# A change to a kernel

A Trainium2 kernel in raw Bass for eight cores. Each change is traced through the code before it is run; then its result is given, and at the end why.

## The reference

~~~python
import math
import jax, jax.numpy as jnp
from jax import lax
import numpy as np
D_MODEL = 2048
BATCH = 8
SEQ = 2048
DEPTH = 2
BRANCH = D_MODEL
HEAD_DIM = 128
FOX_HEADS = BRANCH // HEAD_DIM
DIFF_HEADS = BRANCH // (2 * HEAD_DIM)
DIFF_VDIM = 2 * HEAD_DIM
N_MIXERS = 2
N_FOX = (DEPTH + 1) // 2
N_DIFF = DEPTH // 2
FOX_IN = 4 * BRANCH + FOX_HEADS
DIFF_IN = 4 * BRANCH
NUM_BUCKETS = 32
MAX_DISTANCE = 128
Q_BLOCK = 128
ALPHA = (2 * DEPTH) ** 0.25
BETA = (8 * DEPTH) ** -0.25
LN_EPS = 1e-5
RMS_EPS = 1e-5
kernel_name = 'hybrid_fox_diffattn_deepnorm'
def layer_norm(x, g, b):
    xf = x.astype(jnp.float32)
    mu = jnp.mean(xf, axis=-1, keepdims=True)
    xc = xf - mu
    var = jnp.mean(xc * xc, axis=-1, keepdims=True)
    y = xc * lax.rsqrt(var + LN_EPS) * g.astype(jnp.float32) + b.astype(jnp.float32)
    return y.astype(x.dtype)
def causal_mask(q0, kl):
    qpos = q0 + jnp.arange(Q_BLOCK, dtype=jnp.int32)[:, None]
    kpos = jnp.arange(kl, dtype=jnp.int32)[None, :]
    return kpos <= qpos, qpos - kpos
def t5_bucket(rel):
    n = jnp.maximum(rel, 0)
    max_exact = NUM_BUCKETS // 2
    large = max_exact + (jnp.log(jnp.maximum(n, 1).astype(jnp.float32) / max_exact)
                         / math.log(MAX_DISTANCE / max_exact)
                         * (NUM_BUCKETS - max_exact)).astype(jnp.int32)
    large = jnp.minimum(large, NUM_BUCKETS - 1)
    return jnp.where(n < max_exact, n, large)
def fox_mixer(h, w_in, b_f, w_out):
    B, S, _ = h.shape
    proj = h @ w_in
    q, k, v, z, f = jnp.split(proj, [BRANCH, 2 * BRANCH, 3 * BRANCH, 4 * BRANCH], axis=-1)
    q = q.reshape(B, S, FOX_HEADS, HEAD_DIM)
    k = k.reshape(B, S, FOX_HEADS, HEAD_DIM)
    v = v.reshape(B, S, FOX_HEADS, HEAD_DIM)
    logf = jax.nn.log_sigmoid((f + b_f).astype(jnp.float32))
    c = jnp.cumsum(logf, axis=1).transpose(0, 2, 1)
    scale = HEAD_DIM ** -0.5
    outs = []
    for i in range(S // Q_BLOCK):
        q0 = i * Q_BLOCK
        kl = q0 + Q_BLOCK
        s = jnp.einsum('bqhd,bkhd->bhqk', q[:, q0:kl], k[:, :kl],
                       preferred_element_type=jnp.float32) * scale
        s = s + c[:, :, q0:kl, None] - c[:, :, None, :kl]
        mask, _ = causal_mask(q0, kl)
        s = jnp.where(mask, s, -jnp.inf)
        p = jax.nn.softmax(s, axis=-1)
        outs.append(jnp.einsum('bhqk,bkhd->bqhd', p.astype(v.dtype), v[:, :kl]))
    o = jnp.concatenate(outs, axis=1).reshape(B, S, BRANCH)
    return (o * jax.nn.silu(z)) @ w_out
def diff_mixer(h, w_in, lam_q, lam_k, subln_g, w_out, rel_bias, layer_idx):
    B, S, _ = h.shape
    proj = h @ w_in
    q, k, v, z = jnp.split(proj, [BRANCH, 2 * BRANCH, 3 * BRANCH], axis=-1)
    q = q.reshape(B, S, DIFF_HEADS, 2, HEAD_DIM)
    k = k.reshape(B, S, DIFF_HEADS, 2, HEAD_DIM)
    v = v.reshape(B, S, DIFF_HEADS, DIFF_VDIM)
    lambda_init = 0.8 - 0.6 * math.exp(-0.3 * layer_idx)
    lq = lam_q.astype(jnp.float32)
    lk = lam_k.astype(jnp.float32)
    lam = jnp.exp(jnp.sum(lq[0] * lk[0])) - jnp.exp(jnp.sum(lq[1] * lk[1])) + lambda_init
    scale = HEAD_DIM ** -0.5
    table = rel_bias.astype(jnp.float32)
    outs = []
    for i in range(S // Q_BLOCK):
        q0 = i * Q_BLOCK
        kl = q0 + Q_BLOCK
        mask, rel = causal_mask(q0, kl)
        bias = table[t5_bucket(rel)].transpose(2, 0, 1)
        s = jnp.einsum('bqhmd,bkhmd->bhmqk', q[:, q0:kl], k[:, :kl],
                       preferred_element_type=jnp.float32) * scale
        s = s + bias[None, :, None]
        s = jnp.where(mask, s, -jnp.inf)
        p = jax.nn.softmax(s, axis=-1)
        a = p[:, :, 0] - lam * p[:, :, 1]
        outs.append(jnp.einsum('bhqk,bkhe->bqhe', a.astype(v.dtype), v[:, :kl]))
    o = jnp.concatenate(outs, axis=1).astype(jnp.float32)
    o = o * lax.rsqrt(jnp.mean(o * o, axis=-1, keepdims=True) + RMS_EPS) * subln_g.astype(jnp.float32)
    o = (o * (1.0 - lambda_init)).astype(z.dtype).reshape(B, S, BRANCH)
    return (o * jax.nn.silu(z)) @ w_out
def setup_inputs(seed: int = 0) -> dict:
    key = jax.random.key(seed)
    ks = jax.random.split(key, 13)
    f32 = jnp.float32
    x = jax.random.normal(ks[0], (BATCH, SEQ, D_MODEL), f32)
    fox_w_in = jax.random.normal(ks[1], (N_FOX, D_MODEL, FOX_IN), f32) * D_MODEL ** -0.5
    fox_b_f = jax.random.uniform(ks[2], (N_FOX, FOX_HEADS), f32, minval=1.0, maxval=6.0)
    fox_w_out = jax.random.normal(ks[3], (N_FOX, BRANCH, D_MODEL), f32) * (BRANCH ** -0.5) * BETA
    diff_w_in = jax.random.normal(ks[4], (N_DIFF, D_MODEL, DIFF_IN), f32) * D_MODEL ** -0.5
    diff_lam_q = jax.random.normal(ks[5], (N_DIFF, 2, HEAD_DIM), f32) * 0.1
    diff_lam_k = jax.random.normal(ks[6], (N_DIFF, 2, HEAD_DIM), f32) * 0.1
    diff_subln_g = 1.0 + 0.02 * jax.random.normal(ks[7], (N_DIFF, DIFF_VDIM), f32)
    diff_w_out = jax.random.normal(ks[8], (N_DIFF, BRANCH, D_MODEL), f32) * (BRANCH ** -0.5) * BETA
    rel_bias = jax.random.normal(ks[9], (NUM_BUCKETS, DIFF_HEADS), f32) * 0.5
    ln_g = 1.0 + 0.02 * jax.random.normal(ks[10], (DEPTH, D_MODEL), f32)
    ln_b = 0.02 * jax.random.normal(ks[11], (DEPTH, D_MODEL), f32)
    return {'x': x, 'fox_w_in': fox_w_in, 'fox_b_f': fox_b_f, 'fox_w_out': fox_w_out,
            'diff_w_in': diff_w_in, 'diff_lam_q': diff_lam_q, 'diff_lam_k': diff_lam_k,
            'diff_subln_g': diff_subln_g, 'diff_w_out': diff_w_out, 'rel_bias': rel_bias,
            'ln_g': ln_g, 'ln_b': ln_b}
def reference(x, fox_w_in, fox_b_f, fox_w_out, diff_w_in, diff_lam_q, diff_lam_k,
              diff_subln_g, diff_w_out, rel_bias, ln_g, ln_b):
    for i in range(DEPTH):
        j = i // N_MIXERS
        if i % N_MIXERS == 0:
            y = fox_mixer(x, fox_w_in[j], fox_b_f[j], fox_w_out[j])
        else:
            y = diff_mixer(x, diff_w_in[j], diff_lam_q[j], diff_lam_k[j], diff_subln_g[j],
                           diff_w_out[j], rel_bias, i)
        x = layer_norm(ALPHA * x + y, ln_g[i], ln_b[i])
    return x
~~~

## The kernel

This version passes the check below. Parts that the changes do not touch are left out, as marked.

~~~python
import math
from collections import deque
from contextlib import ExitStack
import numpy as np
import concourse.bass as bass
import concourse.mybir as mybir
from concourse.bass_utils import run_bass_kernel_spmd
F32 = mybir.dt.float32
BF16 = mybir.dt.bfloat16
AF = mybir.ActivationFunctionType
ALU = mybir.AluOpType
AX = mybir.AxisListType
# ... lines 13 to 19 left out
SCALE = 128 ** -0.5
# ... lines 21 to 23 left out
NH = 16
ND = 8
LA = (3, 4)
NP = 6
WSL = 14336
class Op:
    __slots__ = ("eng", "fn", "waits", "sig", "idx", "cnt", "dkey", "dval", "hkey")
    def __init__(self, eng, fn, hkey):
        self.eng, self.fn, self.waits, self.sig = eng, fn, [], False
        self.idx, self.cnt, self.dkey, self.dval, self.hkey = -1, 0, None, 0, hkey
class Prog:
# ... lines 35 to 41 left out
    def _dep(self, op, other):
# ... lines 43 to 46 left out
        op.waits.append(other)
    def _access(self, op, reads, writes):
        for (rg, lo, hi) in reads:
# ... lines 50 to 58 left out
        for (rg, lo, hi) in writes:
# ... lines 60 to 76 left out
    def op(self, eng, fn, reads=(), writes=()):
        o = Op(eng, fn, eng)
        o.idx = len(self.q[eng])
        self._access(o, reads, writes)
        self.q[eng].append(o)
        return o
    def dma(self, eng, key, fn, reads=(), writes=()):
        self.ndma += 1
        o = Op(eng, fn, "dma%d" % self.ndma)
        o.idx = len(self.q[eng])
        key = eng + "_" + key
        o.dkey = key
        self.dcnt[key] = self.dcnt.get(key, 0) + 16
        o.dval = self.dcnt[key]
        self._access(o, reads, writes)
        self.q[eng].append(o)
        return o
    def wait_all(self, eng, ops):
# ... lines 95 to 99 left out
    def emit(self):
# ... lines 101 to 109 left out
        with nc.Block() as block:
            def mk(ename):
                def body(e):
                    seen = {}
                    for o in self.q[ename]:
                        need = {}
                        for w in o.waits:
                            if w.dkey is not None:
                                k, s, v = "d:" + w.dkey, dsem[w.dkey], w.dval
                            else:
                                k, s, v = w.eng, sem[w.eng], w.cnt
# ... lines 121 to 138 left out
class Sched:
# ... lines 140 to 147 left out
    def after(self, dt, fn):
        self.n += 1
        self.d.append((self.t + dt, self.n, fn))
# ... lines 151 to 157 left out
    def merge(self, F, T, lead=0.0, tail=0.0):
# ... lines 159 to 174 left out
def build_program():
# ... lines 176 to 195 left out
    with ExitStack() as st:
        P = Prog(nc, st)
        sc = Sched()
        sb = lambda n, s, d: st.enter_context(nc.sbuf_tensor(n, s, d))
        MB = 94016
        big = {"A": sb("A", [128, 32768], BF16), "B": sb("B", [128, 32768], BF16), "M": sb("M", [128, MB // 2], BF16)}
# ... lines 202 to 204 left out
        class V:
            def __init__(self, buf, off, n, dt=BF16):
                ap = big[buf][:, off // 2:(off + n) // 2]
                self.buf, self.off, self.n, self.es = buf, off, n, 4 if dt == F32 else 2
                self.ap = ap.bitcast(F32) if dt == F32 else ap
                self.r = [(buf, off, off + n)]
            def rr(self, lo, hi):
                return [(self.buf, self.off + lo * self.es, self.off + hi * self.es)]
# ... lines 213 to 219 left out
        oS = [take(16416), take(16416)]
        oP = take(NP * 512)
        oW = take(2 * WSL)
# ... lines 223 to 227 left out
        o = {}
        def small(name, nbytes, dt=F32):
            o[name] = V("M", take(nbytes), nbytes, dt)
            return o[name]
        ident = small("ident", 256, BF16)
        tri = small("tri", 256, BF16)
# ... lines 234 to 240 stand in the diff
            v = V("M", lo_["n"], n, dt)
            lo_["n"] += n
            assert lo_["n"] <= oL + LN_
            return v
        bfb = ltab(64)
        spf = ltab(1024)
# ... lines 247 to 256 left out
        Et = [ltab(1024), ltab(1024)]
        lqk = ltab(2048)
        rst = [ltab(96) for _ in range(12)]
        ln_row = [[V("M", oX, 8192, F32), V("M", oX + 8192, 8192, F32)],
                  [V("M", oS[1], 8192, F32), V("M", oS[1] + 8192, 8192, F32)]]
        xres = [[V("M", oS[0], 8192, F32), V("M", oS[0] + 8192, 8192, F32), V("M", oW + 8192, 8192, F32)],
# ... lines 263 to 270 stand in the diff
            b = (strip * KC + kc) * 512
            return big[buf][:, b + lo:b + hi]
        def rx(buf, strip, kc0, kc1, lo=0, hi=512):
            if lo == 0 and hi == 512:
                return [(buf, (strip * KC + kc0) * 1024, (strip * KC + kc1) * 1024)]
            return [(buf, ((strip * KC + kc) * 512 + lo) * 2, ((strip * KC + kc) * 512 + hi) * 2) for kc in range(kc0, kc1)]
        def xv0(strip, kc, lo, hi):
            b = ((strip % 2) * KC + kc) * 512
            return big["AB"[strip // 2]][:, b + lo:b + hi]
        def rx0(strip, kc0, kc1, lo=0, hi=512):
            return rx("AB"[strip // 2], strip % 2, kc0, kc1, lo, hi)
# ... lines 282 to 286 left out
        def group(lhs, rhs, out, reads, b, n, chunk, done, parts=KC, first=True):
            items = []
            for k0 in range(0, KC, chunk):
# ... lines 290 to 298 left out
                items.append((chunk * mm_ns(n), fn))
            return items
        class Fox:
            def __init__(self, u):
                b = oS[u % 2]
                self.u = u
                self.q = V("M", b, 4096)
                self.k = V("M", b + 4096, 4096)
                self.v = V("M", b + 8192, 4128)
                self.z = V("M", b + 12320, 4096)
# ... lines 309 to 311 left out
        def constants(after):
# ... lines 313 to 315 left out
            P.wait_all("sp", [after])
# ... lines 317 to 334 left out
        def load_w0(u, i):
            w = wslot[i]
            P.dma("pool", "w0s%d" % i, lambda e: e.dma_start(out=runs(w.ap[:, 0:4096]), in_=w0s[u - 1, i].rearrange("c p e -> p c e")), writes=w.rr(0, 4096))
        def sum_w0(i):
            w = wslot[i]
            for out, a, b in ((4, 1, 0), (1, 3, 1), (5, 3, 4), (6, 2, 5)):
                sub1024(w, out, a, b, ALU.subtract)
# ... lines 342 to 347 left out
        def sub_v(o, a, b, n, op):
            lo, hi = n * 1024, n * 1024 + 1024
# ... lines 350 to 359 left out
        def fox_qk(u, i, tc, chunk=2):
            F = fox[u]
# ... lines 362 to 376 left out
        def gate_fox(u, b, blk, nblk, wd):
            F = fox[u]
            t = tzs[tzc["n"] % 2]
            tzc["n"] += 1
            src = pb[b][:, 0:nblk * wd].rearrange("p (b c) -> p b c", b=nblk)
# ... lines 382 to 472 left out
        def put(d, rd, b, add, shp=lambda t: t):
# ... lines 474 to 478 left out
        def wino(u, i, p):
            F, w, tm = fox[u], wslot[i], wt[0]
            W = [V("M", w.off + k * 2048, 2048) for k in range(7)]
            def gate(src, rsrc, d, rd):
                H = tm.H[wn["z"] % 2]
                wn["z"] += 1
                P.op("act", lambda e: e.activation(out=H.ap, in_=src, func=AF.Tanh, scale=0.5), reads=rsrc, writes=H.r)
                def stt():
                    P.op("dve", lambda e: e.scalar_tensor_tensor(out=d, in0=b4(H.ap), scalar=1.0, in1=b4(src), op0=ALU.add, op1=ALU.mult),
                         reads=rsrc + H.r, writes=rd)
                return stt
            def fin(c, b, add):
                st = 2 * p + (c > 20)
                if i == 0:
                    d = F.q if c % 10 == 1 else F.k
                    put(d.ap[:, st * 512:(st + 1) * 512], d.rr(st * 512, st * 512 + 512), b, add)
                elif c % 10 == 1:
                    d, rd = F.z3[:, st * 4:st * 4 + 4, :], F.z.rr(st * 512, st * 512 + 512)
                    if add is None:
                        gate(pb[b][:, :], bank(b), d, rd)()
                    else:
                        tsum(tm.Z, add, b)
                        sc.after(1200, gate(tm.Z.ap, tm.Z.r, d, rd))
                else:
                    put(F.v3[:, st * 4:st * 4 + 4, 0:128], F.v.rr(st * 516, st * 516 + 516), b, add, b4)
            return sum(wino7(W, xp[p], i == 0, tm, fin), [])
# ... lines 505 to 544 left out
        def fox_att(u, pairs):
            F = fox[u]
            bs = bsel[u % 2]
            items = []
            for I in pairs:
                ab = {}
                for j in range(2 * I + 2):
# ... lines 552 to 554 left out
                    def fn(I=I, j=j, nblk=nblk, i0=i0, w=w, ab=ab):
# ... lines 556 to 565 left out
                        P.op("act", lambda e: e.activation(out=pt.ap[:, 0:w], in_=pb[s][:, 0:w], func=AF.Exp,
                                                           bias=bs.ap[:, j * 8 + I:j * 8 + I + 1], scale=SCALE),
# ... lines 568 to 571 left out
                        def pv():
                            b = ab["b"]
                            for n in range(nblk):
                                k = i0 + n - 2 * I
                                first = (j == 0 and n == 0)
                                P.op("pe", lambda e, n=n, k=k, first=first: e.matmul(
                                    pb[b][:, k * 129:(k + 1) * 129], lhsT=pt.ap[:, n * 128:(n + 1) * 128], rhs=F.v3[:, j, :],
                                    start=first, stop=(j == 2 * I + k), skip_group_check=True),
                                    reads=pt.rr(n * 128, n * 128 + 128) + F.v.rr(j * 129, j * 129 + 129), writes=bank(b))
                            if j == 2 * I + 1:
                                fox_fin(u, I, b)
                        push(0, pv)
                    items.append((mm_ns(w) + nblk * mm_ns(129), fn))
            return items
        def fox_fin(u, I, b):
            F = fox[u]
# ... lines 588 to 593 left out
            for k in range(2):
                blk = 2 * I + k
                P.op("dve", lambda e, k=k, blk=blk: e.scalar_tensor_tensor(out=g.ap[:, k * 128:(k + 1) * 128], in0=a3[:, k, 0:128],
                                                                           scalar=r.ap[:, k:k + 1], in1=F.z3[:, blk, :], op0=ALU.mult, op1=ALU.mult),
                     reads=bank(b) + r.r + F.z.rr(blk * 128, blk * 128 + 128), writes=g.rr(k * 128, k * 128 + 128))
            if u == NH - 1 and I < 2:
                def tr():
# ... lines 601 to 608 left out
                    t = gp0[I]
                    P.op("dve", lambda e: e.tensor_copy(out=t.ap[:, 15 * 256:4096], in_=pbh[s][:, 0:256]), reads=bank(s), writes=t.rr(15 * 256, 4096))
                sc.after(3000, tr)
                return
            P.dma("sp", "g0%d" % gi, lambda e: e.dma_start(
                out=gtd[0][256 * I:256 * I + 256, u * 128:(u + 1) * 128].rearrange("(k p) c -> p k c", p=128),
                in_=g.ap.rearrange("p (k c) -> p k c", k=2)),
                reads=g.r, writes=[("g0", I * NH + u, I * NH + u + 1)])
            g_st.add((0, I, u))
            if u == NH - 2 and I == 0:
# ... lines 619 to 625 stand in the diff
            t = gp0[I]
            P.dma("sp", "gz%d_%d" % (I, c0), lambda e: e.dma_start_transpose(
                out=t.ap[:, c0 * 256:(c0 + nc_) * 256].rearrange("p (c t) -> p c t", c=nc_),
                in_=gtd[0][256 * I:256 * I + 256, c0 * 128:(c0 + nc_) * 128]),
                reads=[("g0", I * NH + c0, I * NH + c0 + nc_)], writes=t.rr(c0 * 256, (c0 + nc_) * 256))
        def load_wo(li, p4, c0=0, c1=8):
            w = wo[li][p4]
            P.dma("pool", "wo%d%d" % (p4, c0), lambda e: e.dma_start(out=runs(w.ap[:, c0 * 1024:c1 * 1024]), in_=wo_in[li][p4, c0:c1].rearrange("c p e -> p c e")),
                  writes=w.rr(c0 * 1024, c1 * 1024))
        def call(fn, *a):
            return (0.0, lambda: fn(*a))
        out_dmas = []
# ... lines 638 to 644 stand in the diff
                r = ln_row[li][i]
                P.dma(eng, "ln%d" % i, lambda e, src=src, r=r: e.dma_start(out=r.ap, in_=src[li:li + 1, :].partition_broadcast(128)), writes=r.r)
        junks = [junk, V("M", oW, 1024)]
# ... lines 648 to 654 stand in the diff
                bk = next_bank()
                def done():
                    xs_ = x.ap[:, p4 * 512:(p4 + 1) * 512]
                    rxs = x.rr(p4 * 512, (p4 + 1) * 512)
                    P.op("dve", lambda e: e.scalar_tensor_tensor(out=xs_, in0=xs_, scalar=float(ALPHA), in1=pb[bk][:, :], op0=ALU.mult, op1=ALU.add,
                                                                 accum_out=c(p4)),
                         reads=rxs + bank(bk), writes=rxs + rc(p4, p4 + 1))
                    def square():
                        P.op("act", lambda e: e.activation(out=junk.ap, in_=xs_, func=AF.Square, accum_out=c(4 + p4)),
                             reads=rxs, writes=junk.r + rc(4 + p4, 5 + p4))
                    sc.after(1200 if p4 == 3 else 2000, square)
                    if p4 == 3:
                        sc.after(2500, lambda: epi_ln(li, b))
                w = wo[li][p4]
# ... lines 669 to 671 left out
        def epi_step(li, blocks, tile, last=None):
            parts = {}
            for b in blocks:
# ... lines 675 to 677 left out
                parts[b] = epi_block(li, b, lambda kc, t=t, t2=t2, lo=lo: (t.ap[:, kc * 256 + lo:kc * 256 + lo + 128] if kc < kl else
# ... lines 679 to 682 left out
            if blocks[0] == 0:
                order = [(0, 0), (1, 0), (0, 1), (1, 1)]
                if li == 0:
                    order += [(0, 2), (1, 2), (2, 0), (2, 1), (2, 2), (0, 3), (1, 3), (2, 3)]
                else:
                    order = [(b, i) for b in blocks for i in (0, 1)] + [(b, i) for i in (2, 3) for b in blocks]
            elif li == 0 and blocks[-1] == 15:
                order = [(14, 0), (15, 0), (14, 1), (14, 2), (14, 3), (15, 1), (15, 2), (15, 3)]
# ... lines 691 to 701 stand in the diff
            P.op("dve", lambda e: e.reduce_sum(out=c(8, 2), in_=stt.ap[:, 0:8].rearrange("p (a b) -> p a b", a=2), axis=AX.X), reads=rc(0, 8), writes=rc(8, 10))
            P.op("dve", lambda e: e.tensor_single_scalar(out=c(10, 2), in_=c(8, 2), scalar=-1.0 / D, op=ALU.mult), reads=rc(8, 10), writes=rc(10, 12))
            P.op("dve", lambda e: e.tensor_tensor(out=c(12), in0=c(10), in1=c(10), op=ALU.mult), reads=rc(10, 11), writes=rc(12, 13))
            P.op("dve", lambda e: e.tensor_tensor(out=c(13), in0=c(11), in1=c(12), op=ALU.add), reads=rc(11, 13), writes=rc(13, 14))
# ... lines 706 to 717 stand in the diff
                if hi % 1024 == 0:
                    hf = hi // 1024 - 1
                    o = P.dma("sp", "xo%d_%d" % (b % 3, hf), lambda e: e.dma_start(out=dst[b * 128:(b + 1) * 128, hf * 1024:hi], in_=x.ap[:, hf * 1024:hi]),
                              reads=x.rr(hf * 1024, hi), writes=[("x1d", 2 * b + hf, 2 * b + hf + 1)] if li == 0 else [])
                    if li == 1:
                        out_dmas.append(o)
# ... lines 724 to 735 stand in the diff
            d = big["B"][:, tc * 8192:(tc + 1) * 8192].rearrange("p (c t) -> p c t", c=KC)[:, :, lo:lo + 128]
            P.dma("sp", "xt%d" % (b % 2), lambda e: e.dma_start_transpose(out=d, in_=xb.ap),
                  reads=xb.r, writes=rx("B", tc, 0, KC, lo, lo + 128))
        kbuf = [V("A", 49152, 8192), V("A", 57344, 8192)]
        qbuf, vbuf, zbuf = V("M", oS[0] + 8192, 8192), V("M", oS[0], 8192), V("M", oW + 10240, 8192)
        q3, k3 = qbuf.ap.rearrange("p (m t) -> p m t", m=2), [k.ap.rearrange("p (m t) -> p m t", m=2) for k in kbuf]
# ... lines 742 to 748 stand in the diff
                  "vs": [slot("M", oW + 18432 + 2048 * k) for k in range(3)]}
        NW = ND * 4
        wun = [[] for _ in range(NW)]
        wpend = [[] for _ in range(NW)]
        neglam = misc.ap[:, 5:6]
        r_neglam = misc.rr(5, 6)
        RING = 17408
        near = [V("M", oT, 2048, F32), V("M", lqk.off, 2048, F32)]
        sqj = V("M", oP + 2048, 512)
        dg = [V("M", oG + 1024, 512), V("M", oG + 1536, 512), V("M", oP + 2560, 512)]
        gp = [V("A", k * 8192, 8192) for k in (0, 1, 3, 4)]
        def load_w1(n, extra=None):
            s = wextra[extra].pop(0) if extra else wfree.popleft()
            q = len(wun[n])
            wun[n].append(s)
            P.dma("pool", "w1_%s%d" % (s.buf, s.off), lambda e: e.dma_start(out=s.ap, in_=w1s[n, q]), writes=s.r)
        def sum_w1(n, extra=None):
            w = wun[n]
            assert len(w) == 4
            for k in range(3):
                w.append(wextra[extra].pop(0) if extra else wfree.popleft())
            for q, (o, a, b) in enumerate(((4, 1, 0), (1, 3, 1), (5, 3, 4), (6, 2, 5))):
                wpend[n].append(lambda o=o, a=a, b=b: sub_v(w[o], w[a], w[b], 0, ALU.subtract))
                sc.after(1500 * q if n > 3 else 0, lambda: wpend[n].pop(0)() if wpend[n] else None)
# ... lines 773 to 777 left out
        def diff_setup():
            lq = V("M", lqk.off, 1024, F32)
            lk = V("M", lqk.off + 1024, 1024, F32)
            P.dma("sp", "d0", lambda e: e.dma_start(out=lq.ap, in_=lam_q.partition_broadcast(128)), writes=lq.r)
            P.dma("sp", "d1", lambda e: e.dma_start(out=lk.ap, in_=lam_k.partition_broadcast(128)), writes=lk.r)
            P.dma("sp", "d2", lambda e: e.dma_start(out=gain.ap, in_=subln_g.partition_broadcast(128)), writes=gain.r)
            P.dma("sp", "d3", lambda e: e.dma_start(out=nb31.ap, in_=rel31.partition_broadcast(128)), writes=nb31.r)
            sc.after(30000, lambda: diff_setup2(lq, lk))
        def diff_setup2(lq, lk):
            P.op("dve", lambda e: e.tensor_tensor(out=lq.ap, in0=lq.ap, in1=lk.ap, op=ALU.mult), reads=lq.r + lk.r, writes=lq.r)
# ... lines 788 to 809 left out
        def unit(u, kind, p):
# ... lines 811 to 817 left out
            def gate(src, rsrc, st, m):
                H = tm.H[wn["z"] % 2]
                wn["z"] += 1
                P.op("act", lambda e: e.activation(out=H.ap, in_=src, func=AF.Tanh, scale=0.5), reads=rsrc, writes=H.r)
                def stt():
# ... lines 823 to 869 left out
        class Blk:
# ... lines 871 to 931 left out
            def comb(self):
# ... lines 933 to 935 left out
                rc = lambda a, n=1: st.rr(a, a + n)
                if k:
                    s3 = st.ap[:, 0:10].rearrange("p (m c) -> p m c", m=2)[:, :, 4 - k:5]
                    P.op("dve", lambda e: e.reduce_sum(out=c(10, 2), in_=s3, axis=AX.X), reads=rc(4 - k, k + 1) + rc(9 - k, k + 1), writes=rc(10, 2))
                    s0, s1, r0, r1 = c(10), c(11), rc(10), rc(11)
                else:
                    s0, s1, r0, r1 = c(4), c(9), rc(4), rc(9)
# ... lines 943 to 997 left out
        def diff_fin(B):
            u, i, st = B.u, B.i, B.st
            I = i // 2
            acc = pb[B.acc][:, 0:256]
            c = lambda a, n=1: st.ap[:, a:a + n]
            rc = lambda a, n=1: st.rr(a, a + n)
# ... lines 1004 to 1006 left out
            P.op("act", lambda e: e.activation(out=sqj.ap[:, 0:256], in_=acc, func=AF.Square, accum_out=c(17)), reads=bank(B.acc), writes=sqj.r + rc(17))
            P.op("pool", lambda e: e.tensor_scalar(out=c(18), in0=c(16), scalar1=256.0 * RMS_EPS, scalar2=c(17), op0=ALU.mult, op1=ALU.add),
                 reads=rc(16, 2), writes=rc(18))
            P.op("pool", lambda e: e.tensor_tensor(out=c(19), in0=c(18), in1=nhalf.ap[:, 0:1], op=ALU.pow), reads=rc(18) + nhalf.r, writes=rc(19))
            def tr():
# ... lines 1012 to 1022 left out
                done_fin.add((u, i, "t"))
            def stage_c():
                if own.get(("z", i // 8, 0)) != u:
                    sc.after(500, stage_c)
                    return
                P.op("dve", lambda e: e.scalar_tensor_tensor(out=g.ap, in0=acc, scalar=c(19), in1=z3[:, i, :], op0=ALU.mult, op1=ALU.mult),
                     reads=bank(B.acc) + rc(19) + zbuf.rr(i * 256, i * 256 + 256), writes=g.r)
                done_fin.add((u, i))
                sc.after(1500, lambda: accs.append(B.acc))
                if u == ND - 1:
                    sc.after(2500, tr)
                    return
                P.dma("sp", "g1%d" % n, lambda e: e.dma_start(out=gtd[1][128 * i:128 * i + 128, u * 256:(u + 1) * 256], in_=g.ap),
                    reads=g.r, writes=[("g1", i * 8 + u, i * 8 + u + 1)])
                g_st.add((1, i, u))
            sc.after(3000, stage_c)
        def load_gp(I, c0, nc_):
            assert all((1, i, c // 2) in g_st for i in (2 * I, 2 * I + 1) for c in range(c0, c0 + nc_))
            t = gp[I % 4]
            P.dma("sp", "gp%d_%d" % (I % 4, c0), lambda e: e.dma_start_transpose(
                out=t.ap[:, c0 * 256:(c0 + nc_) * 256].rearrange("p (c t) -> p c t", c=nc_),
                in_=gtd[1][256 * I:256 * I + 256, c0 * 128:(c0 + nc_) * 128]),
                reads=[("g1", i * 8 + c0 // 2, i * 8 + (c0 + nc_) // 2) for i in (2 * I, 2 * I + 1)], writes=t.rr(c0 * 256, (c0 + nc_) * 256))
        PV_LAG = 10000
# ... lines 1047 to 1053 stand in the diff
                tp = sum(c for b in bl for c, _ in b.pv)
                q = p = 0.0
                for b in bl:
                    b.tp = []
                    for n, (c, f) in enumerate(b.qk):
                        self.qk.append((c, f, b, n, qa + (qb - qa) * q / tq))
                        q += c
                    for c, f in b.pv:
                        b.tp.append(pa + (pb_ - pa) * p / tp)
                        p += c
            def can_q(self):
                if not self.qk:
                    return False
                b = self.qk[0][2]
                return self.qk[0][3] != 0 or (cnt["nr"] < 2 and ring.find((b.i + 1) * 512) is not None and len(self.blocks) < NAT - 2)
            def do_q(self):
                c, f, b, n, _ = self.qk.popleft()
                if n == len(b.qk) - 1:
                    self.blocks.append(b)
                sc.run((c, f))
            def start(self, force=False):
                if not self.pv and self.blocks:
                    b = self.blocks[0]
                    if accs and b.ready is not None and (force or b.ready <= sc.t):
# ... lines 1078 to 1084 stand in the diff
                    sc.run(self.pv.popleft()[:2])
            def force(self):
                self.start(True)
                if self.pv:
                    sc.run(self.pv.popleft()[:2])
                    if self.can_q():
                        self.do_q()
                elif self.can_q():
                    self.do_q()
                else:
                    assert sc.d, (cnt, ring.live, [(b.u, b.i, b.ready) for b in self.blocks], self.qk and (self.qk[0][2].u, self.qk[0][2].i, self.qk[0][3]))
# ... lines 1096 to 1100 left out
        DT = DiffT()
        fpos = {"t": 0.0}
        def flow(F):
            for it in F:
                DT.pump(fpos["t"])
                sc.run(it)
                fpos["t"] += it[0]
        def bar_q(u, p):
            left = lambda: not any(x[2].u == u and x[2].i // 8 == p for x in DT.qk)
            DT.until(left)
        def bar_pv(u, p):
            DT.until(lambda: all((u, i) in done_pv for i in range(16) if p == 0 or i >= 8))
        def bar_fin(u, p):
            DT.until(lambda: all((u, i) in done_fin for i in range(p * 8, p * 8 + 8)))
        def finish_g(I):
            DT.until(lambda: all((ND - 1, i, "t") in done_fin for i in (2 * I, 2 * I + 1)))
# ... lines 1117 to 1125 left out
        load_w0(1, 0)
        load_w0(1, 1)
        for tc in range(4):
            gs = [fox_qk(0, 0, tc, 4), fox_qk(0, 1, tc, 4)] + [fox_vz(0, b, 4) for b in range(4 * tc, 4 * tc + 4)]
            if tc < 3:
                F = [g[c] for c in range(4) for g in gs]
            else:
                F = sum(gs, [])
            if tc == 2:
                for n, f in enumerate(sum_x(xp[0])):
                    F.insert(3 + n * 2, (0.0, f))
            if tc == 3:
                F.insert(8, (0.0, lambda: sum_w0(0)))
            sc.merge(F, [])
        pj["banks"] = [0, 1, 7]
        fox_setup()
        s1 = sum_x(xp[1])
# ... lines 1143 to 1156 stand in the diff
                        sc.after(18000, lambda: sum_w0(i))
                    F.append(call(nxt))
            else:
                F += wino(u, 0, 0) + wino(u, 1, 0) + [call(load_wo, 0, p4) for p4 in range(3)] + [call(load_wo, 0, 3, 0, 4)] + wino(u, 0, 1) + wino(u, 1, 1)
                F.insert(-8, call(load_gp0, 1, 0, 15))
                F.insert(0, call(load_wo, 0, 3, 4, 8))
            T = [call(fox_bsel, u - 1)] + fox_att(u - 1, (0, 7, 1, 6, 2, 5, 3, 4))
            if u == NH - 1:
                T += [call(fox_bsel, u)] + fox_att(u, range(3)) + [call(load_res, 0, b) for b in range(2)]
            sc.merge(F, T, lead=9000 if u == 1 else 0, tail=12000 if u == NH - 1 else 0)
        load_rows(0)
        load_res(0, 2)
        load_res(0, 3)
# ... lines 1170 to 1176 stand in the diff
                T = fox_att(NH - 1, [3, 4])
            elif n < 4:
                T = fox_att(NH - 1, [n + 4])
            if n == 1:
# ... lines 1181 to 1189 stand in the diff
                G.insert(2, [call(load_w1, 1) for q in range(4)])
            G = sum(G, [])
            if n == 7:
                for k, f in enumerate([f for k, f in enumerate(sums0) if k % 4 < 2]):
                    G.insert(16 + 5 * k, call(f))
                for k, f in enumerate([f for k, f in enumerate(sums0) if k % 4 >= 2]):
                    G.insert(len(G) if k > 4 else 64 + 5 * k, call(f))
            sc.merge(G, T)
        seq = [(0, k, 0) for k in range(3)] + [(0, k, 1) for k in range(3)] + [(0, 3, 1), (0, 3, 0)]
        for u in range(1, ND):
            for k in range(4 if u < ND - 1 else 2):
                ps = (0, 1) if u == ND - 1 or (u == ND - 2 and k == 3) else (1, 0)
                seq += [(u, k, p) for p in ps]
        seq += [(ND - 1, k, p) for p in range(2) for k in (2, 3)]
        ucost = lambda k: 56 * mm_ns(512) if k < 2 else 224 * mm_ns(128)
        at, pos = {}, 0.0
        for n, (u, k, p) in enumerate(seq):
            at[n] = pos
            pos += ucost(k)
        end = pos
        seen = {}
        nxt_load = {"n": 2, "k": 0}
        def feed(extra=None):
# ... lines 1213 to 1215 left out
            load_w1(n, extra)
# ... lines 1217 to 1222 left out
        for n, (u, k, p) in enumerate(seq):
            m = 4 * u + k
            second = seen.get(m, False)
            seen[m] = True
            if u and k == 1:
                flow([call(bar_q, u - 1, p)])
            if u and k == 2:
                flow([call(bar_pv, u - 1, p)])
            if u and k == 3:
# ... lines 1232 to 1246 stand in the diff
                    for q in range(3):
                        G.insert(8 - q, [call(f) for f in sums1[4 - 2 * q:6 - 2 * q]])
                if k == 2:
                    for q in range(5):
                        G.insert(5 - q, [call(f) for f in sums1[14 - 2 * q:16 - 2 * q]])
            if second:
                H = []
                for q, g in enumerate(G):
                    H.append(g)
                    def rel(m=m, q=q):
                        if m not in (1, 2) or PROD[PORD[q]][1] not in ((4, 5, 6) if m == 1 else range(7)):
                            wfree.append(wun[m][PROD[PORD[q]][1]])
                        x = max(m + 1, 3)
                        if m >= 2 and x < NW and len(wun[x]) == 4 and len(wfree) >= 3:
                            sum_w1(x)
                        while nxt_load["n"] < NW and len(wfree) > (3 if len(wun[x]) < 7 and nxt_load["n"] > x else 0):
                            feed()
                    H.append([call(rel)])
                G = H
            if k == 0 and u and not second:
                G.insert(0, [call(diff_E, u)])
            if (u, k, p) == (ND - 1, 1, 1):
                G.insert(0, [call(wfree.extend, [slot("A", 49152 + 2048 * q) for q in range(3)])])
            if (u, k, p) == (ND - 1, 2, 0):
                G.insert(3, [call(sum_w1, 4 * u + 3)])
            if (u, k, p) == (ND - 1, 2, 1):
                G.insert(0, [call(load_gp, 0, 0, 14), call(load_wo, 1, 0), call(load_res, 1, 0), call(load_wo, 1, 1), call(load_gp, 1, 0, 14)])
            flow(sum(G, []))
        load_res(1, 1)
        load_wo(1, 2)
        for dt, f in ((4000, call(load_res, 1, 2)), (8000, call(load_wo, 1, 3)), (10000, call(load_res, 1, 3)), (16000, call(load_rows, 1, "pool")),
                      (24000, call(load_gp, 2, 0, 14)), (34000, call(load_gp, 3, 0, 14))):
            sc.after(dt, f[1])
        late = [4, 5, 6, 7]
        def load_late(force=False):
            if not late:
                return
            if not all((ND - 1, i) in done_fin for i in range(16)):
                assert not force
                sc.after(2000, load_late)
                return
# ... lines 1288 to 1294 stand in the diff
                flow([call(finish_g, I)])
            G = epi_step(1, bl, lambda I: gp[I % 4], lambda I: h7[I])
            for I in ((4, 5), (6,), (7,))[n] if n < 3 else ():
                G.append([(0.0, lambda I=I: load_gp(I, 0, 14))])
            flow(sum(G, []))
        sc.poll(flush=True)
# ... lines 1301 to 1353 left out
_PROG = {}
def kernel(x, fox_w_in, fox_b_f, fox_w_out, diff_w_in, diff_lam_q, diff_lam_k, diff_subln_g, diff_w_out,
# ... lines 1356 to 1366 left out
    res = run_bass_kernel_spmd(_PROG["nc"], maps, core_ids=list(range(8)))
    return np.stack([r["y"] for r in res.results], axis=0).astype(np.float32)
~~~

## The check

Each version is built for the chip and then run in the instruction-level simulator with its race detector on. The run must end, and the outputs must be finite and agree with the reference within bounds. A version can fail by a data race, a semaphore race, a deadlock, NaN or inf, wrong values, a read of memory that it has not written, or a refusal by the build. The simulator fills memory that was never written with NaN and refuses most reads of bytes that still belong to an earlier tile.

## Change 1, to the kernel above

~~~diff
--- before.py
+++ after.py
@@ -234,7 +234,7 @@
         tril = small("tril", 256, BF16)
         nhalf = small("nhalf", 8)
         rin = [small("rin%d" % i, 48) for i in range(2)]
-        lnst = [small("lnst%d" % i, 64) for i in range(4)]
+        lnst = [small("lnst%d" % i, 96) for i in range(2)]
         Pt = [V("M", oP + s * 512, 512) for s in range(NP)]
         lo_ = {"n": oL}
         def ltab(n, dt=F32):
@@ -263,8 +263,8 @@
                 [V("A", 16384, 8192, F32), V("A", 40960, 8192, F32), V("M", oW + 1024, 8192, F32), V("M", oW + 18432, 8192, F32),
                  V("A", 57344, 8192, F32), V("M", oS[0] + 8192, 8192, F32), V("M", oS[0], 8192, F32), V("M", oW + 10240, 8192, F32)]]
         xbf = [V("M", oW + 16384, 4096), V("M", oW + 20480, 4096)]
-        xr3 = V("B", 24576, 8192, F32)
-        res = lambda li, b: xres[1][b % 8] if li else xr3 if b == 3 else xres[0][b % 3]
+        xr3 = {3: V("B", 24576, 8192, F32)}
+        res = lambda li, b: xres[1][b % 8] if li else xr3[b] if b in xr3 else xres[0][b % 3]
         wo = [[V("A", p4 * 16384, 16384) for p4 in range(4)],
               [V("B", p4 * 16384, 16384) for p4 in range(4)]]
         def xv(buf, strip, kc, lo, hi):
@@ -619,7 +619,7 @@
                 sc.after(6000, lambda: load_gp0(0, 0, 15))
             if u == NH - 1 and 2 <= I < 6:
                 sc.after(4000, lambda: load_gp0(I, 15, 1))
-        gp0 = [V("M", oW, 8192) if c < 0 else V("B", c * 8192, 8192) for c in (7, -1, 5, 4, 6, 7, 6, -1)]
+        gp0 = [V("M", oW, 8192) if c < 0 else V("B", c * 8192, 8192) for c in (7, -1, 5, 4, 6, 7)] + [V("M", oS[1] + 8192, 8192), V("M", oW, 8192)]
         g_st = set()
         def load_gp0(I, c0, nc_):
             assert all((0, I, c) in g_st for c in range(c0, c0 + nc_))
@@ -638,7 +638,7 @@
         def load_res(li, b, eng='sp'):
             x = res(li, b)
             src = x_in if li == 0 else x1d
-            P.dma(eng, "xr%d" % (b % 8 if li else 3 if b == 3 else b % 3), lambda e: e.dma_start(out=x.ap, in_=src[b * 128:(b + 1) * 128, :]),
+            P.dma(eng, "xr%d" % (b % 8 if li else b if b in xr3 else b % 3), lambda e: e.dma_start(out=x.ap, in_=src[b * 128:(b + 1) * 128, :]),
                   reads=[] if li == 0 else [("x1d", 2 * b, 2 * b + 2)], writes=x.r)
         def load_rows(li, eng='sp'):
             for i, src in enumerate((ln_g, ln_b)):
@@ -648,7 +648,7 @@
         def epi_block(li, b, lhs, rlhs):
             x = res(li, b)
             junk = junks[li]
-            stt = lnst[b % 4]
+            stt = lnst[b % 2]
             c = lambda k: stt.ap[:, k:k + 1]
             rc = lambda k0, k1: stt.rr(k0, k1)
             def part(p4):
@@ -691,11 +691,11 @@
             else:
                 order = [(b, i) for b in blocks for i in range(4)]
             return [parts[b](i) for b, i in order]
-        STEPS = [[[0, 1, 2], [3]], [[0, 1, 2, 3]]]
         PAIRS = [[2 * n, 2 * n + 1] for n in range(2, 8)]
+        STEPS = [[[0, 1, 2], [3]] + PAIRS, [[0, 1, 2, 3]] + PAIRS]
         def epi_ln(li, b):
             x = res(li, b)
-            stt = lnst[b % 4]
+            stt = lnst[b % 2]
             g, bb = ln_row[li]
             c = lambda k, n=1: stt.ap[:, k:k + n]
             rc = lambda k0, k1: stt.rr(k0, k1)
@@ -706,12 +706,24 @@
             P.op("pool", lambda e: e.tensor_scalar(out=c(14), in0=c(13), scalar1=-1.0, scalar2=LN_EPS, op0=ALU.mult, op1=ALU.add), reads=rc(13, 14), writes=rc(14, 15))
             P.op("pool", lambda e: e.tensor_tensor(out=c(15), in0=c(14), in1=nhalf.ap[:, 0:1], op=ALU.pow), reads=rc(14, 15) + nhalf.r, writes=rc(15, 16))
             dst = x1d if li == 0 else y_out
+            P.op("pool", lambda e: e.tensor_tensor(out=c(16), in0=c(10), in1=c(15), op=ALU.mult), reads=rc(10, 11) + rc(15, 16), writes=rc(16, 17))
             def center(lo, hi):
                 P.op("dve", lambda e: e.scalar_tensor_tensor(out=x.ap[:, lo:hi], in0=x.ap[:, lo:hi], scalar=c(10), in1=g.ap[:, lo:hi], op0=ALU.add, op1=ALU.mult),
                      reads=x.rr(lo, hi) + rc(10, 11) + g.rr(lo, hi), writes=x.rr(lo, hi))
             def scale(lo, hi):
                 P.op("dve", lambda e: e.scalar_tensor_tensor(out=x.ap[:, lo:hi], in0=x.ap[:, lo:hi], scalar=c(15), in1=bb.ap[:, lo:hi], op0=ALU.mult, op1=ALU.add),
                      reads=x.rr(lo, hi) + rc(15, 16) + bb.rr(lo, hi), writes=x.rr(lo, hi))
+                leave(lo, hi)
+            def norm(lo, hi):
+                P.op("act", lambda e: e.activation(out=x.ap[:, lo:hi], in_=x.ap[:, lo:hi], func=AF.Identity, scale=c(15), bias=c(16)),
+                     reads=x.rr(lo, hi) + rc(15, 17), writes=x.rr(lo, hi))
+            def weigh(lo, hi):
+                P.op("dve", lambda e: e.tensor_tensor(out=x.ap[:, lo:hi], in0=x.ap[:, lo:hi], in1=g.ap[:, lo:hi], op=ALU.mult),
+                     reads=x.rr(lo, hi) + g.rr(lo, hi), writes=x.rr(lo, hi))
+            def shift(lo, hi, eng):
+                P.op(eng, lambda e: e.tensor_tensor(out=x.ap[:, lo:hi], in0=x.ap[:, lo:hi], in1=bb.ap[:, lo:hi], op=ALU.add),
+                     reads=x.rr(lo, hi) + bb.rr(lo, hi), writes=x.rr(lo, hi))
+            def leave(lo, hi):
                 if li == 0:
                     xb = xbf[b % 2]
                     P.op("act", lambda e: e.activation(out=xb.ap[:, lo:hi], in_=x.ap[:, lo:hi], func=AF.Copy), reads=x.rr(lo, hi), writes=xb.rr(lo, hi))
@@ -724,12 +736,20 @@
                     elif hf == 1:
                         x1_tr(b)
                     if hf == 1 and li == 0 and 0 < b < 13:
-                        load_res(0, b + 3)
+                        sc.after(6000, lambda: load_res(0, b + 3, "act"))
                     if hf == 1 and li == 1 and b < 8:
                         sc.after(5000, lambda: load_res(1, b + 8))
             for n in range(4):
-                sc.after(500 + 900 * n, lambda n=n: center(n * 512, n * 512 + 512))
-                sc.after(4100 + 900 * n, lambda n=n: scale(n * 512, n * 512 + 512))
+                lo = n * 512
+                if li == 0 and b < 15:
+                    sc.after(500 + 900 * n, lambda lo=lo: center(lo, lo + 512))
+                    sc.after(4100 + 900 * n, lambda lo=lo: scale(lo, lo + 512))
+                    continue
+                pool = b < 15 or n in (0, 2)
+                sc.after(2200 + 900 * n, lambda lo=lo: norm(lo, lo + 512))
+                sc.after(3200 + 1000 * n, lambda lo=lo: weigh(lo, lo + 512))
+                sc.after(4200 + 1350 * n, lambda lo=lo, pool=pool: shift(lo, lo + 512, "pool" if pool else "dve"))
+                sc.after(5800 + 1350 * n, lambda lo=lo: leave(lo, lo + 512))
         def x1_tr(b):
             tc, lo = b // 4, (b % 4) * 128
             xb = xbf[b % 2]
@@ -742,7 +762,8 @@
         v3, z3 = [v.ap.rearrange("p (b c) -> p b c", b=16) for v in (vbuf, zbuf)]
         own = {}
         slot = lambda buf, o: V(buf, o, 2048)
-        wfree = deque([slot("M", oS[1] + 2048 * k) for k in range(8)] + [slot("M", oW + 24576 + 2048 * k) for k in range(2)] + [slot("M", oP)])
+        wfree = deque([slot("M", oS[1] + 2048 * k) for k in range(4)] + [slot("M", oW + 24576 + 2048 * k) for k in range(2)] + [slot("M", oP)] +
+                      [slot("M", oS[1] + 2048 * k) for k in range(4, 8)])
         h7 = [V("A", 7168, 1024), V("A", 15360, 1024), V("A", 55296, 1024), V("A", 56320, 1024),
               V("M", oW + 26624, 1024), V("M", oW + 27648, 1024), V("M", oP, 1024), V("M", oP + 1024, 1024)]
         wextra = {"q": [slot("A", 57344 + 2048 * k) for k in range(3)], "vr": [slot("M", oW + 10240 + 2048 * k) for k in range(4)],
@@ -1047,7 +1068,7 @@
         accs = deque([5, 6])
         class DiffT:
             def __init__(self):
-                self.qk, self.blocks, self.pv = deque(), deque(), deque()
+                self.qk, self.blocks, self.pv, self.tq = deque(), deque(), deque(), 0
             def add(self, u, order, qa, qb, pa, pb_):
                 bl = [Blk(u, i) for i in order]
                 tq = sum(c for b in bl for c, _ in b.qk)
@@ -1078,7 +1099,8 @@
                         self.blocks.popleft()
                         self.pv.extend((c, f, t) for (c, f), t in zip(b.pv, b.tp))
             def pump(self, pos):
-                if self.can_q() and self.qk[0][4] <= pos:
+                if self.can_q() and self.qk[0][4] <= pos and self.tq <= sc.t:
+                    self.tq = sc.t + 450 + 1.6 * self.qk[0][0]
                     self.do_q()
                 self.start()
                 if self.pv and self.pv[0][2] <= pos:
@@ -1143,14 +1165,21 @@
         ones0(1)
         for u in range(1, NH):
             F = []
-            if u < NH - 1:
+            if u == 1:
+                G = wino(1, 0, 0)
+                G.insert(len(G) - 6, call(sum_w0, 1))
+                F += G
+                G = wino(1, 1, 0)
+                for k in range(0, 16, 2):
+                    G.insert(1 + 4 * k, call(s1[k]))
+                    G.insert(2 + 4 * k, call(s1[k + 1]))
+                F += G + wino(1, 0, 1)
+                F.append((0.0, lambda: (load_w0(2, 0), sc.after(13000, lambda: sum_w0(0)))))
+                F += wino(1, 1, 1)
+                F.append((0.0, lambda: (load_w0(2, 1), sc.after(18000, lambda: sum_w0(1)))))
+            elif u < NH - 1:
                 for i in range(2):
                     G = wino(u, i, 0)
-                    if u == 1 and i == 0:
-                        for k in range(0, 16, 2):
-                            G.insert(2 + 2 * k, call(s1[k]))
-                            G.insert(3 + 2 * k, call(s1[k + 1]))
-                        G.append(call(sum_w0, 1))
                     F += G + wino(u, i, 1)
                     def nxt(u=u, i=i):
                         load_w0(u + 1, i)
@@ -1170,7 +1199,7 @@
         for I in range(2, 5):
             load_gp0(I, 0, 15)
         sums0 = sum_x(xq[0])
-        for n, bl in enumerate(STEPS[0] + PAIRS):
+        for n, bl in enumerate(STEPS[0]):
             G = epi_step(0, bl, lambda I: gp0[I])
             T = []
             if n == 0:
@@ -1181,9 +1210,9 @@
                 G.append([call(load_gp0, 5, 0, 15)])
             if n == 4:
                 T = [call(drain), call(diff_setup)]
-                G.insert(3, [(0.0, lambda: sc.after(8000, lambda: load_gp0(7, 0, 16)))])
+                G.insert(1, [call(load_gp0, 6, 0, 16)])
+                G.insert(3, [(0.0, lambda: sc.after(10000, lambda: load_gp0(7, 0, 16)))])
             if n == 5:
-                G.insert(0, [call(load_gp0, 6, 0, 16)])
                 G.insert(1, [call(load_w1, 0) for q in range(4)])
             if n == 6:
                 G.insert(1, [call(sum_w1, 0)])
@@ -1232,15 +1261,15 @@
                 flow([call(bar_fin, u - 1, p)])
             if k == 2 and second and u < ND - 1:
                 order = MIX if u < ND - 2 else P0 + P1
-                DT.add(u, order, at[n], at[n + 5] - 3000, at[n + 1] + 7000, at[n + 7] + 3000)
+                DT.add(u, order, at[n], at[n + 5] - 3000, at[n + 1] + (7000 if u < ND - 2 else 11000), at[n + 7] + 3000)
             if (u, k, p) == (ND - 1, 2, 0):
-                DT.add(u, range(8), at[n], at[n + 1] + 4000, at[n + 1] + 5000, at[n + 3])
-                DT.add(u, range(8, 16), at[n + 1] + 4000, end + 10000, at[n + 3], end + 25000)
+                DT.add(u, range(8), at[n], at[n + 1] + 8000, at[n + 2] - 3000, at[n + 3] + 6000)
+                DT.add(u, range(8, 16), at[n + 1] + 8000, end + 10000, at[n + 3] + 6000, end + 25000)
             G = unit(u, k, p)
             if u == 0 and p == 0 and k < 3:
                 if k == 0:
-                    G.insert(1, [call(sum_w1, 1, "q")])
                     G.insert(4, [call(feed, "vr") for q in range(4)])
+                    G.insert(6, [call(sum_w1, 1, "q")])
                 if k == 1:
                     G.insert(5, [call(sum_w1, 2, "vs")])
                     sums1 = sum_x(xq[1])
@@ -1288,7 +1317,7 @@
             while late:
                 load_res(1, late.pop(0))
         sc.after(30000, load_late)
-        for n, bl in enumerate(STEPS[1] + PAIRS):
+        for n, bl in enumerate(STEPS[1]):
             if n == 1:
                 flow([call(finish_g, 7), call(load_late, True)])
             for I in sorted({b // 2 for b in bl}):
~~~

### Trace

1. Diff in order.
 - `lnst`: four 64-byte tiles become two of 96 bytes, indexed `b % 2`.
 - `xr3` becomes a dict, with the same buffer and DMA key.
 - `gp0[6]` moves from B at 49152 to M at `oS[1] + 8192`, 8192 bytes. `gp0[7]` stays at `oW`.
 - `STEPS` absorbs `PAIRS`.
 - `epi_ln`: new column 16 on pool; new `norm`/`weigh`/`shift`/`leave` path for li=1 and b=15; `load_res` is delayed and issued from act.
 - `wfree` is reordered.
 - `DiffT.pump` gains a `tq` throttle.
 - Layer-0 unit 1 is reordered around `sum_w0` and the `s1` sums.
 - The loop headers now use `STEPS[...]`; `load_gp0(6)` moves from n=5 to n=4, and `load_gp0(7)` runs at +10000.
 - `DT.add` windows change, and `sum_w1(1, "q")` moves from position 1 to 6.

2. Statistics size. Columns reach 16, so 17 floats are 68 bytes, inside 96. The total for these tiles falls from 256 to 192 bytes, so space is no concern.

3. Statistics sharing. Can two live blocks use one tile? For li=0 the order is (0,0),(1,0),(0,1),(1,1),(0,2),(1,2),(2,0),(2,1),(2,2),(0,3). Blocks 0 and 2 both take `lnst[0]`. `accum_out=c(p4)` of block 2 overwrites c(0), c(1) and c(2) before block 0 reaches part 3 and `epi_ln(0)` reduces `stt.ap[:, 0:8]`. Block 0 therefore gets three parts of its sum from block 2's rows. The squares c(4..6) follow the same pattern. For li=1 the order is parts 0 and 1 of blocks 0..3, then part 2 of each, then part 3. Blocks 0 and 2 mix, and so do 1 and 3. The values stay finite, and mean and variance come from mixed rows. With rows of similar statistics the error is a few percent, so its size against the bound is not certain by itself.

4. Later pairs. Blocks 4 and 6 share a tile, but two whole blocks of matmuls separate the last use from the next write. These are in order.

5. New operands. `activation` with `scale=c(15), bias=c(16)` takes [P,1] operands in SBUF, which the Trainium skill on ScalarE allows. c(16) is written on pool from c(10)·c(15), so (x + c10)·c15 is x·c15 + c16: the algebra agrees. `shift` on pool touches SBUF only. Reads and writes are declared (`rc(15, 17)` covers both columns). `leave` is scheduled after the `shift` of its slice (5800 against 4200, same stride), and the slices are program-ordered. This closes.

6. The new home of `gp0[6]`. Who else uses M at `oS[1]+8192 .. +16384` between its load at n=4 and its last read? The steps number n=0 [0,1,2], n=1 [3], n=2 [4,5], n=3 [6,7], n=4 [8,9], n=5 [10,11], n=6 [12,13], n=7 [14,15]. Blocks 12 and 13 thus read `gp0[6]` throughout step 6.

7. `wfree` by hand, writing S0..S7 for `oS[1] + 2048*k`. It starts S0,S1,S2,S3,W24576,W26624,P,S4,S5,S6,S7.
 - n=5: `G.insert(1, [call(load_w1, 0) for q in range(4)])` pops S0..S3. `gp0[6]` begins at S4, so there is no clash.
 - n=6: `G.insert(1, [call(sum_w1, 0)])` pops three: W24576, W26624, P.
 - n=6: the next line, inside the same `if n == 6`, is `G.insert(2, [call(load_w1, 1) for q in range(4)])`. It pops S4,S5,S6,S7, which are exactly `oS[1]+8192 .. +16384`, all 8192 bytes of `gp0[6]`.

8. Does that line really belong to n=6? The hunk starting at 1181 holds nine old lines and ends with `G.insert(1, [call(sum_w1, 0)])` at 1189. The kernel prints `G.insert(2, ...)` next at the same indentation, followed by the dedented `G = sum(G, [])`. It does.

9. Position inside step 6. `epi_step` returns one list per `(b, i)`, eight in all, in order (12,0),(12,1)... After the inserts G is [(12,0)], sum_w1, load_w1(1)×4, [(12,1)], ..., [(13,3)]. Seven of the eight groups are issued after the four DMAs that write `gp0[6]`.

10. What does the dependency tracking do? `load_w1` declares `writes=s.r`, so each DMA waits for the matmuls of (12,0) already recorded. Matmuls of (12,1) onward declare reads of the tile and are recorded after the DMA, so they wait for it. Everything is ordered, and no race results. Those matmuls take layer-1 weight quarters `w1s[1, q]` as `lhsT` in place of the transposed gated attention. The bytes are written and finite.

11. Did the old code have this clash? The old order gave load 0 S0..S3, sums S4..S6, load 1 S7,W24576,W26624,P, while `gp0[6]` lay in B. No clash there. The new home together with the reorder creates it. The split at `kl` in `epi_step` has left-out lines, but columns below `kl` come from `t`, which is overwritten whole.

12. Consequence: block 12 columns 512..2047 and all of block 13 receive weights·W_out as y. Rows 1536..1791 of x1 lose their layer-0 mixer output, layer norm runs on that, and every later query in layer 1 attends to them. The error is gross on 256 rows.

13. Remaining places. `gp0[7]` at `oW` is loaded at +10000 in n=4; its range ends at oW+8192, below `xbf` at +16384. The layer-0 residual at `oW + 8192` starts where it ends. `tq` only delays issue, and `force` bypasses it. `sum_w1(1, "q")` at position 6 takes extra slots in A. No hang shows in the printed lines.

14. Weighing. The overwritten `gp0[6]` is certain on every schedule because it is in program order and tracked. The mixed statistics of blocks 0 and 1 add smaller errors. Both are ordered and finite, so the forecast is values outside the bounds.

Verdict before the run: it gives wrong values (chance of passing: 4 in 100).

### Result

The version gave wrong values.

~~~text
output 0 (8, 2048, 2048): relative error 2.312e-02 (under 2e-2 is asked for); farthest at (1, 1704, 106): 0.11286253482103348 for 0.4822833240032196
~~~

## Trying a fix

Steps 7 to 12: row 1704 is in block 13, whose `gp0[6]` slots take `load_w1(1)`; the 2.312e-02 fits. Step 3's shared statistics likely add error. The load must follow step 6's matmuls; four statistics tiles in the old 256 bytes need 16 columns, so column 14 is reused.

~~~diff
--- before.py
+++ after.py
@@ -235,5 +235,5 @@
         nhalf = small("nhalf", 8)
         rin = [small("rin%d" % i, 48) for i in range(2)]
-        lnst = [small("lnst%d" % i, 96) for i in range(2)]
+        lnst = [small("lnst%d" % i, 64) for i in range(4)]
         Pt = [V("M", oP + s * 512, 512) for s in range(NP)]
         lo_ = {"n": oL}
@@ -649,5 +649,5 @@
             x = res(li, b)
             junk = junks[li]
-            stt = lnst[b % 2]
+            stt = lnst[b % 4]
             c = lambda k: stt.ap[:, k:k + 1]
             rc = lambda k0, k1: stt.rr(k0, k1)
@@ -696,5 +696,5 @@
         def epi_ln(li, b):
             x = res(li, b)
-            stt = lnst[b % 2]
+            stt = lnst[b % 4]
             g, bb = ln_row[li]
             c = lambda k, n=1: stt.ap[:, k:k + n]
@@ -707,5 +707,5 @@
             P.op("pool", lambda e: e.tensor_tensor(out=c(15), in0=c(14), in1=nhalf.ap[:, 0:1], op=ALU.pow), reads=rc(14, 15) + nhalf.r, writes=rc(15, 16))
             dst = x1d if li == 0 else y_out
-            P.op("pool", lambda e: e.tensor_tensor(out=c(16), in0=c(10), in1=c(15), op=ALU.mult), reads=rc(10, 11) + rc(15, 16), writes=rc(16, 17))
+            P.op("pool", lambda e: e.tensor_tensor(out=c(14), in0=c(10), in1=c(15), op=ALU.mult), reads=rc(10, 11) + rc(15, 16), writes=rc(14, 15))
             def center(lo, hi):
                 P.op("dve", lambda e: e.scalar_tensor_tensor(out=x.ap[:, lo:hi], in0=x.ap[:, lo:hi], scalar=c(10), in1=g.ap[:, lo:hi], op0=ALU.add, op1=ALU.mult),
@@ -716,6 +716,6 @@
                 leave(lo, hi)
             def norm(lo, hi):
-                P.op("act", lambda e: e.activation(out=x.ap[:, lo:hi], in_=x.ap[:, lo:hi], func=AF.Identity, scale=c(15), bias=c(16)),
-                     reads=x.rr(lo, hi) + rc(15, 17), writes=x.rr(lo, hi))
+                P.op("act", lambda e: e.activation(out=x.ap[:, lo:hi], in_=x.ap[:, lo:hi], func=AF.Identity, scale=c(15), bias=c(14)),
+                     reads=x.rr(lo, hi) + rc(14, 16), writes=x.rr(lo, hi))
             def weigh(lo, hi):
                 P.op("dve", lambda e: e.tensor_tensor(out=x.ap[:, lo:hi], in0=x.ap[:, lo:hi], in1=g.ap[:, lo:hi], op=ALU.mult),
@@ -1217,5 +1217,5 @@
             if n == 6:
                 G.insert(1, [call(sum_w1, 0)])
-                G.insert(2, [call(load_w1, 1) for q in range(4)])
+                G.append([call(load_w1, 1) for q in range(4)])
             G = sum(G, [])
             if n == 7:
~~~

The appended load is recorded after every matmul of blocks 12 and 13, so the tracked writes wait for their reads of `gp0[6]`. Blocks 0 to 3 get separate statistics, and column 14 is dead once column 15 is computed. The slot sequence and 256-byte total stay within proven bounds. The remaining risk is the early `gp0[6]` load against the last attention values in the same bytes, which depends on the left-out `merge` and `drain`. Chance of passing: 83 in 100.

The patched version passed the check.

The pass confirms that the patch cures the fault; it was not run on a chip. Neither the moved load nor the statistics hunks were tested alone, so the run does not prove how much each contributes. The patch gives up issuing `load_w1(1)` after the first of step 6's eight groups, and now issues it at the end of that step. It also gives up the halved `lnst` and its column 16. The forecast's remaining risk rested on the left-out `merge` and `drain`, and the check found no fault there.

## Why change 1 failed

The rule is that ordered accesses do not preserve a tile that is still needed. `_access` makes a later write wait for the reads already recorded, and a read recorded after that write gets the new bytes. Most of the body of `_access` is left out, so this reading rests on the declared reads and writes; a run that ends in wrong values with no race reported fits it. Before the change, `gp0[6]` lay in `B`, outside the slots that `wfree` hands out, and `lnst[b % 4]` gave the interleaved blocks 0 to 3 a tile each. A chip that keeps this order would also read the overwritten bytes.

The trace in hindsight. The forecast was right, and for the right cause. Steps 7 to 10 decided it by popping `wfree` by hand and placing the load after one of eight groups. Step 4 is false: "two whole blocks of matmuls separate the last use from the next write". Between blocks 4 and 6 only block 5 stands, so one block. Step 3's mixing holds on recount, and step 14's "blocks 0 and 1" is right over the two layers: block 1 mixes only in layer 1. The farthest error lies in block 13, whose own statistics are not mixed, so it points to `gp0[6]`.

Step 11 rested partly on left-out lines of `epi_step`, as it said. Its sentence "The new home together with the reorder creates it" gives the reorder too large a part, because the new home alone is enough: under the old order `sum_w1(0)` would take the first three of the last four `oS[1]` slots and `load_w1(1)` the fourth, also in step 6. The reorder only decides which writes land there.

To carry over. When a tile moves into memory that a free list also hands out, or that list is reordered, pop the list by hand and place each write into the popped slots, load or sum, against the tile's last reader. When a set of statistics tiles shrinks, check the interleaved block order of each layer separately.
